# A change to a kernel

A Trainium2 kernel in raw Bass. Each change is traced through the code before it is run; then its result is given, and at the end why.

## The inputs

From the reference program:

~~~python
D_MODEL = 1024
BATCH = 1
SEQ = 256
DEPTH = 2
POOL_GROUPS = 4
POOL_GROUP_DIM = 128
POOL_WIDTH = POOL_GROUPS * POOL_GROUP_DIM
POOL_WINDOWS = (2, 4, 8, 16)
LRU_HEADS = 10
LRU_HEAD_DIM = 128
LRU_WIDTH = LRU_HEADS * LRU_HEAD_DIM
CONV_WIDTH = 4
LRU_C = 8.0
D_FF = 2816
EPS = 1e-6
IN_WIDTH = POOL_WIDTH + 2 * LRU_WIDTH + 2 * D_MODEL
GRID_W = 64
CTX_LEN = 256
N_MIXERS = 2
RMS_EPS = 1e-6
RW_HEAD = 64
RW_WIDTH = D_MODEL
RW_HEADS = RW_WIDTH // RW_HEAD
W_LORA = 64
A_LORA = 64
RW_IN_COLS = 4 * RW_WIDTH + 2 * (W_LORA + A_LORA)
RW_MIX_COLS = 3 * RW_WIDTH + 2 * (W_LORA + A_LORA)
GN_EPS = 64e-5
DA_HEADS = 8
DA_HEAD = 64
DA_VHEAD = 2 * DA_HEAD
DA_QW = DA_HEADS * 2 * DA_HEAD
DA_VW = DA_HEADS * DA_VHEAD
DA_GW = DA_VW
DA_IN_COLS = 2 * DA_QW + DA_VW + DA_GW
SUBLN_EPS = 1e-5
ROPE_THETA = 10000.0
ROPE_FREQS = DA_HEAD // 4
Q_BLOCK = 128
N_A = (DEPTH + 1) // 2
N_B = DEPTH // 2
_drawn_inputs = setup_inputs
def setup_inputs(seed=0):
    out = dict(first_inputs(seed))
    for name, value in second_inputs(seed + 1).items():
        if name != "x":
            out[name + "_2"] = value
    return out
def setup_inputs(seed=0):
    import zlib
    import numpy as np
    out = dict(_drawn_inputs(seed))
    spreads = {}
    factors = {'norm_ffn1': 4.375,
     'norm_mix': 3.768,
     'pool_b': 6.376,
     'conv_b': 3.109,
     'lru_b_a': 8.0,
     'lru_b_x': 8.0,
     'norm_ffn2': 5.512,
     'final_norm': 2.673,
     'norm_g_2': 6.323,
     'rw_w2_2': 64.0,
     'rw_a0_2': 6.805,
     'rw_a2_2': 7.511,
     'rw_ka_2': 2.861,
     'rw_gn_g_2': 64.0,
     'rw_gn_b_2': 64.0,
     'da_qn_2': 64.0,
     'da_kn_2': 64.0,
     'da_lam_2': 5.321,
     'da_subln_2': 64.0,
     'rw_kk_2': 8.0}
    for name, (base, spread) in spreads.items():
        noise = np.random.default_rng([zlib.crc32(name.encode()), seed]).standard_normal(out[name].shape)
        drawn = base * np.exp(spread * noise) if base else spread * noise
        out[name] = jnp.asarray(drawn.astype(out[name].dtype))
    for name, factor in factors.items():
        out[name] = (out[name] * factor).astype(out[name].dtype)
    return out
~~~

## The kernel

This version passes the check below. Parts that the changes do not touch are left out, as marked.

~~~python
import math
import numpy as np
import concourse.bass as bass
from concourse import mybir
F32 = mybir.dt.float32
ALU = mybir.AluOpType
ACT = mybir.ActivationFunctionType
AX_X = mybir.AxisListType.X
P = 128
D = 1024
DC = D // P
T = 256
# ... lines 13 to 40 left out
PAIRS = D // (2 * HEAD)
# ... lines 42 to 49 left out
TURNS = PAIRS * GROUPS
# ... lines 51 to 134 left out
    def __init__(self, after=None, follow=None, **lanes):
# ... lines 136 to 208 left out
                    o.add((lay, ffn, "down", unit, "second"), "dve")
            if f == FFNS - 1 and i == CONTEXT_AFTER:
                o.add(("context", "mean_square"), "act")
    for lay in range(LAYERS):
        feed_forward(lay, "ffn1", 2 * lay)
        for h in range(LH):
            o.add((lay, "u_lru", h), "dve")
            if h == 0:
                o.add((lay, "mix", "mean_square"), "act")
        for g in range(PG):
            o.add((lay, "u_pool", g), "dve")
        for h in range(LH):
            o.add((lay, "u_gelu", h), "dve")
            if h == MOD_TILE_GELU:
                o.add(("mod", tile_of_mixer(lay)), "dve")
        for h in range(LH):
            o.add((lay, "gate_a", h), "act")
            o.add((lay, "gate_x", h), "act")
        o.add(("mod", tile_of_mixer(lay) + 1), "dve")
        for m in range(2 * DC):
            o.add((lay, "g_logit", m), "dve")
            if m < PG:
                o.add((lay, "pool_mix", m), "dve")
        for name in ("pool_up", "lru_up", "w_out"):
            for m in range(DC):
                o.add((lay, name, m), "dve")
        feed_forward(lay, "ffn2", 2 * lay + 1)
    first = o.lane_place[(LAYERS - 1, "ffn2", "down", 0, "first")][1]
    for i, bank in enumerate((3, 4, 1, 2, 0, 6, 7, 5)):
        o.banks["main"][(first + i) % BANKS] = bank
    return o
FIRST = first_order()
RKV_UNITS = 3 * DC // 2
KK_AFTER = {DC // 2 + 1 + i: (2 * i, 2 * i + 1) for i in range(PAIRS // 2)}
FINAL_AFTER = 1
UNIT_BANKS = ("p16", "p7", "p23", "p45")
def second_a_order():
    o = Order(FIRST, follow={"late": "main", "side": "main"}, main=(0, 1, 2, 5, 6, 7), late=(), side=())
    o.add(("x", "mean_square"), "act")
    for m in (4 * DC, 4 * DC + 1):
        o.add(("rw_in", m), "act")
    for u in range(RKV_UNITS):
        for bank in UNIT_BANKS:
            o.add(("rkv", u, bank), "dve")
        if u == FINAL_AFTER:
            o.add(("final", "mean_square"), "act")
        for n in KK_AFTER.get(u, ()):
            o.add(("kk_sums", n), "act")
    left = [o.bank(name) for name in o.in_lane["main"]]
    for lane, banks in (("late", (0, 1, 2, 5)), ("side", (6, 7))):
        o.banks[lane] = sorted(banks, key=lambda bank: len(left) - 1 - left[::-1].index(bank))
    for m in range(3 * DC, 4 * DC):
        if m < 3 * DC + 2:
            kind = "wa"[m - 3 * DC]
            o.add((kind, 0, 0), "act", "side")
            o.add((kind, 0, 1), "act", "side")
        o.add(("rw_in", m), "act", "late")
        if m == 3 * DC + 1:
            o.add(("kk_norm", 0), "dve", "side")
    for d in range(2):
# ... lines 269 to 275 stand in the diff
    if place in ("bk_turned", "v_turned", "kv"):
        return [(place, q, "act")] if inside else []
    names = []
    if place == "middle":
        if q == 0:
            names += [("w", 1, 0, "act"), ("w", 1, 1, "act")]
        if g == 0 and ahead:
            names += [("kk_norm", pair + 1, "dve")]
        if g == 1 and inside:
            names += [("bonus", pair, "dve")]
        if g == 3 and behind:
            names += [("o_norm", pair - 1, "dve")]
    if place == "end":
        if g == 0 and ahead:
            names += [("a", pair + 1, 0, "act"), ("a", pair + 1, 1, "act")]
        if g == 1 and behind:
            names += [("o_mean", pair - 1, "dve")]
        if g == 2 and behind:
            names += [("o_var", pair - 1, "act")]
        if g == 3 and pair + 2 < PAIRS:
            names += [("w", pair + 2, 0, "act"), ("w", pair + 2, 1, "act")]
    return names
def scan_order():
    o = Order(SECOND_A, main=(6, 7))
    for q in range((PAIRS + 1) * GROUPS):
        for place in PLACES:
            for *name, by in scan_tiles(q, place):
                o.add(tuple(name), by)
    return o
SCAN = scan_order()
ITEMS = tuple(("k", h) for h in range(DA_HEADS)) + tuple(("q", h) for h in range(DA_HEADS))
HALVES = 2 * DA_HEADS
def second_b_order():
    o = Order(SCAN, main=(2, 3, 4, 5, 0, 1, 6), values=(7,))
    for m in range(DC):
        o.add(("rw_out", m), "dve", "values" if m == DC - 1 else "main")
    o.add(("da_mean_square", 0), "act")
    o.add(("da_mean_square", 1), "act")
    for i, item in enumerate(ITEMS):
        o.add(item, "act")
        if i >= 1:
            o.add(("mean_square", i - 1), "act")
        if i >= 2:
            o.add(("turned", i - 2), "dve")
    last = len(ITEMS) - 1
    o.add(("mean_square", last), "act")
    o.add(("turned", last - 1), "dve")
    o.add(("v", 0), "act", "values")
    o.add(("turned", last), "dve")
    o.add(("lam",), "act")
    o.add(("v_turned", 0), "act")
    for i in range(HALVES):
        o.add(("scores", i, 0), "act")
        o.add(("scores", i, 1), "act")
        if i >= 1:
            o.add(("probs_turned", i - 1), "act")
        if i >= 2 and i % 2 == 0:
            o.add(("v_turned", i // 2), "act")
        if i >= HALVES - 2:
            o.add(("g", i - HALVES + 2), "act")
# ... lines 336 to 346 left out
    for i in range(1, HALVES):
        behind = [("probs_turned", i - 1)] + ([("v_turned", i // 2)] if i % 2 == 0 else [])
# ... lines 349 to 541 left out
def build(nc, weights, ada_in, x_in, p1_in, lam_in, const_in, ctx_in, p2_in, c_in, lora_in, lam_vec_in, out):
# ... lines 543 to 720 left out
    with nc.Block() as block:
        @block.sync
        def _(sp):
# ... lines 724 to 735 left out
            for i in range(SECOND_B_SLOTS):
                r = (RING_SHIFT + i) % RING
                if i == 0:
                    sp.wait_ge(s.act_taken, SCAN.taken(("bk_turned", TURNS - GROUPS - 1)))
                elif i == 1:
                    sp.wait_ge(s.os_full, STEPS * (PAIRS - 1))
                elif i == 2:
                    sp.wait_ge(s.act_taken, SCAN.taken(("bk_turned", TURNS - 1)))
                elif i == 3:
                    sp.wait_ge(s.os_full, STEPS * PAIRS)
                elif i == 4:
                    sp.wait_ge(s.act_taken, SCAN.taken(("v_turned", TURNS - 1)))
# ... lines 748 to 755 left out
        def _(pe):
# ... lines 757 to 981 left out
            def first_gram(q):
                pair, g = divmod(q, GROUPS)
                b = pair % 2
                if g == 0:
                    pe.wait_ge(s.pair_ready, pairs_ready(pair, 1))
                    if pair == 0 and q == 0:
                        pe.wait_ge(s.first_backward_ready, 1)
                if q >= 2:
                    pe.wait_ge(s.xy_taken[q % 2], level_count(q - 2, LEVELS - 1))
                for u in range(4):
                    jj, d = divmod(u, 2)
                    for h in range(2):
                        alpha = ar[halves[h], b, d, 2 * g + jj, 0:CHUNK]
                        beta = bk[halves[h], b, d, 2 * g + jj, 0:CHUNK]
                        mm_(ps_first[q % 2][halves[h], 0, u, :], alpha, beta, start=True, stop=True)
                        mm = mm_(ps_first[q % 2][halves[h], 1, u, :], beta, alpha, start=True, stop=True)
                mm.then_inc(s.first_gram_full, 1)
            def stacked_gram(q):
                pair, g = divmod(q, GROUPS)
                b = pair % 2
                if q >= 1:
                    pe.wait_ge(s.gram_taken, q)
                for u in range(4):
                    jj, d = divmod(u, 2)
                    for h in range(2):
                        mm = mm_(stack_at[h][:, u, :], bk[halves[h], b, d, 2 * g + jj, :], ar[halves[h], b, d, 2 * g + jj, :],
                                 start=True, stop=True)
                mm.then_inc(s.stack_full, 1)
            def turned_bk(q):
                pair, g = divmod(q, GROUPS)
                out_ = st.bank(("bk_turned", q), 512)
# ... lines 1013 to 1016 left out
            def turned_v(q):
# ... lines 1018 to 1020 left out
                out_ = st.bank(("v_turned", q), 512)
# ... lines 1022 to 1061 left out
            def side(q, place):
                for name in scan_tiles(q, place):
                    kind, n = name[0], name[1]
                    name = name[:-1]
                    out_ = st.bank(name, T2)
                    if kind == "kv":
                        pe.wait_ge(s.gram_taken, q + 1)
                        pe.wait_ge(s.act_taken, SCAN.taken(("v_turned", q)))
                        for u in range(4):
                            jj, d = divmod(u, 2)
                            for h in range(2):
                                mm = mm_(out_[halves[h], u * HEAD:(u + 1) * HEAD], gram_at(q % 2, jj, d, h)[HEAD:P, 0:CHUNK],
                                         uv[HEAD:P, q % 2, u, h * HEAD:(h + 1) * HEAD], start=True, stop=True)
                    elif kind == "kk_norm":
                        mm = spread(out_, kk_root[:, n, :, :])
                    elif kind in ("w", "a"):
                        mm = low_rank(out_, *name)
                    elif kind == "o_mean":
                        pe.wait_ge(s.o_summed, n + 1)
                        mm = mm_(out_, mean_of_head, rkv[:, DC + n, :], start=True, stop=True)
                    elif kind == "o_var":
                        pe.wait_ge(s.o_squared, n + 1)
                        token_sums(out_, kk_sq)
                        continue
                    elif kind == "o_norm":
                        pe.wait_ge(s.o_inverse, n + 1)
                        mm = spread(out_, o_root)
                    elif kind == "bonus":
                        pe.wait_ge(s.bonus_in, n + 1)
                        mm = mm_(out_, same_head, tmp2, start=True, stop=True)
                    mm.then_inc(s.bank_full, 1)
# ... lines 1093 to 1097 left out
                    pe.wait_ge(s.o_taken, k)
                for d in range(2):
                    for h in range(2):
                        mm = mm_(ps_z[halves[h], d, :], ar[halves[h], pair % 2, d, 2 * g + jj, 0:CHUNK],
                                 s_state[halves[h], d, :], start=True, stop=True)
                mm.then_inc(s.z_full, 1)
            def solve(k):
                q, jj = divmod(k, 2)
                if jj == 0:
                    pe.wait_ge(s.xy_taken[q % 2], level_count(q, LEVELS - 1))
                pe.wait_ge(s.z_taken, k + 1)
                for d in range(2):
                    for h in range(2):
                        mm = mm_(ps_u[h][:, d, :], y_done[halves[h], q % 2, 2 * jj + d, :],
                                 z_buf[halves[h], 0, d * HEAD:(d + 1) * HEAD], start=True, stop=True)
                mm.then_inc(s.u_full, 1)
            def out_and_state(k):
                q, jj = divmod(k, 2)
                pair, g = divmod(q, GROUPS)
                par = q % 2
                pe.wait_ge(s.u_taken, k + 1)
                for d in range(2):
                    for h in range(2):
                        mm_(ps_o[halves[h], d, :], s_state[halves[h], d, :], ar[halves[h], pair % 2, d, 2 * g + jj, CHUNK:],
                            start=True, stop=False)
                for d in range(2):
                    for h in range(2):
                        mm_(ps_o[halves[h], d, :], uv[:, par, 2 * jj + d, h * HEAD:(h + 1) * HEAD],
                            gram_at(par, jj, d, h)[:, CHUNK:], start=False, stop=True)
                for d in range(2):
                    for h in range(2):
                        cols = slice(h * HEAD, (h + 1) * HEAD)
                        mm = mm_(ps_s[halves[h], d, :], bk_t[:, par, 2 * jj + d, cols], uv[:, par, 2 * jj + d, cols],
                                 start=True, stop=True)
                mm.then_inc(s.os_full, 1)
            pe.wait_ge(s.lora_in, 4)
            pe.wait_ge(s.lora_loaded, 16)
            for i, kind in enumerate("wa"):
                for d in range(2):
                    low_rank(st.bank((kind, 0, d), T2), kind, 0, d).then_inc(s.bank_full, 1)
                rw_in(3 * DC + i)
            pe.wait_ge(s.kk_inverse, 1)
            spread(st.bank(("kk_norm", 0), T2), kk_root[:, 0, :, :]).then_inc(s.bank_full, 1)
            for m in range(3 * DC + 2, 3 * DC + 6):
                rw_in(m)
            first_gram(0)
            rw_in(4 * DC - 2)
            lower_product(0, 1)
            last_gate = st.bank(("rw_in", 4 * DC - 1), T2)
            for kc in range(DC):
                if kc == DC // 2:
                    next_inverse(0, 1)
                mm = st.piece(last_gate, h2[:, kc, :], kc == 0, kc == DC - 1)
            mm.then_inc(s.bank_full, 1)
            lower_product(0, 2)
            assert st.k == SECOND_A_FROM * SLOT_TILES + SECOND_A_TILES
            st.finish(SECOND_A_FROM + SECOND_A_SLOTS)
            st.start(SCAN)
            first_gram(1)
            next_inverse(0, 2)
# ... lines 1158 to 1178 stand in the diff
                if k >= 0:
                    state_product(k + 1)
                lower_product(q, 5)
                if ahead:
                    next_inverse(q + 1, 1)
# ... lines 1184 to 1189 stand in the diff
                    out_and_state(k + 1)
# ... lines 1191 to 1197 stand in the diff
            def rw_out(pieces):
                for kc, m in pieces:
                    pe.wait_ge(s.y_ready, kc + 1)
                    mm = sb.piece(psum[:, SECOND_B.bank(("rw_out", m)), :], gate[:, kc, :], kc == 0, False)
                    if sb.to_release:
                        mm.then_inc(s.slot_used, sb.to_release)
                        sb.to_release = 0
            def some(n, pieces):
                part, pieces[:n] = pieces[:n], []
                rw_out(part)
            pe.wait_ge(s.xy_taken[1], level_count(TURNS - 1, LEVELS - 1))
            pe.wait_ge(s.gram_taken, TURNS)
            pieces = [(kc, m) for kc in range(DC - 1) for m in range(4)]
            for k in (2 * TURNS - 2, 2 * TURNS - 1):
                state_product(k)
                some(4, pieces)
                solve(k)
                some(4, pieces)
                out_and_state(k)
                some(4, pieces)
            some(4, pieces)
            pe.wait_ge(s.s_updated, 2 * TURNS + 1)
            pieces = [(kc, m) for kc in range(DC - 1) for m in (4, 5)]
            side(TURNS + 1, "end")
            some(4, pieces)
            side(TURNS + 2, "end")
            some(4, pieces)
            side(TURNS + 3, "middle")
            some(6, pieces)
            pe.wait_ge(s.dve_taken, SCAN.taken(("o_norm", PAIRS - 1)))
            pe.wait_ge(s.act_taken, SCAN.taken(("o_var", PAIRS - 1)))
            some(14, [(kc, m) for kc in range(DC - 1) for m in (6, 7)])
            pe.wait_ge(s.y_ready, DC)
            mean_squares = [psum[:, SECOND_B.bank(("da_mean_square", c)), 0:T] for c in range(2)]
            def squares_of(m):
                for c in range(2):
                    if m == 0:
                        sb.bank(("da_mean_square", c))
                    pe.wait_ge(s.out_squared, 2 * m + c + 1)
                    mm = mm_(mean_squares[c], mean_of_d, sq2[:, m, c * T:(c + 1) * T], start=(m == 0), stop=(m == DC - 1))
                    if m == DC - 1:
                        mm.then_inc(s.bank_full, 1)
            for m in range(DC):
                mm = sb.piece(psum[:, SECOND_B.bank(("rw_out", m)), :], gate[:, DC - 1, :], False, True)
                mm.then_inc(s.bank_full, 1)
                if m >= 2:
                    squares_of(m - 2)
            squares_of(DC - 2)
            squares_of(DC - 1)
            def mean_square_of(i):
                pe.wait_ge(s.squared, i + 1)
                n = T2 if ITEMS[i][0] == "k" else T
                mm_(sb.bank(("mean_square", i), n), mean_of_head, squares[:, i % 2, 0:n],
                    start=True, stop=True).then_inc(s.bank_full, 1)
            def turned(i):
                kind, h = ITEMS[i]
                pe.wait_ge(s.scaled, i + 1)
                src = k_all[:, h, T:T2] if kind == "k" else q_all[:, h, :]
                mm_(sb.bank(("turned", i)), c_view("rope_turn"), src, start=True, stop=True).then_inc(s.bank_full, 1)
            at = sb.k
# ... lines 1258 to 1292 left out
            def turned_v_of(h):
                pe.wait_ge(s.act_taken, SECOND_B.taken(("v", h)))
                out_ = sb.bank(("v_turned", h), T2)
# ... lines 1296 to 1385 left out
        def _(act):
# ... lines 1387 to 1510 left out
                                         scale=p2_col("kk", n)).then_inc(s.kk_squared, 1)
                if u == RKV_UNITS - 2:
                    act.wait_ge(s.act_taken, SECOND_A.taken(("kk_sums", PAIRS - 1)))
                    nc.scalar.activation(kk_root, kk_root, ACT.Sqrt, bias=eps[:, 1:2]).then_inc(s.kk_rooted, 1)
                if u == RKV_UNITS - 1:
                    act.wait_ge(s.mixed, 2)
                    act.wait_ge(s.lora_zeroed, 1)
                    for i in range(2):
                        for d, rows in enumerate((slice(0, HEAD), slice(HEAD, P))):
                            nc.scalar.activation(lora_of[rows, i, d, :], lora_lo[rows, i, :],
                                                 ACT.Copy if i else ACT.Tanh).then_inc(s.lora_in, 1)
            def take_gate(m):
                act.wait_ge(s.bank_full, SECOND_A.full(("rw_in", m)))
                nc.scalar.activation(gate[:, m - 3 * DC, :], psum[:, SECOND_A.bank(("rw_in", m)), :],
                                     ACT.Silu).then_inc(s.act_taken, 1)
            def scan_tile(*name):
                order = SECOND_A if name in SECOND_A.place else SCAN
                act.wait_ge(s.bank_full, order.full(name))
                return psum[:, order.bank(name), :]
            def exponentials(n, d):
                act.wait_ge(s.decays_summed, 2 * n + d + 1)
                w_ = w_of(n)[:, d, :]
                nc.scalar.activation(prod[d][:, :, 1:], w_.rearrange("p (j t) -> p j t", t=CHUNK), ACT.Exp, scale=-1.0)
                nc.scalar.activation(p_end[:, n % 2, d, :], w_[:, CHUNK - 1::CHUNK], ACT.Exp,
                                     scale=-1.0).then_inc(s.ends_taken, 1)
                act.wait_ge(s.ends_taken, 2 * n + d + 1)
                nc.scalar.activation(w_, w_, ACT.Exp).then_inc(s.products_ready, 1)
            def take_gates(kind, n):
                if kind == "w" and n >= 1:
                    act.wait_ge(s.bonus_in, n)
                i, dst, scale, bias = (0, w_of(n), DECAY / 2, eps[:, 4:5]) if kind == "w" else (1, a_of(n), 0.5, eps[:, 5:6])
                order = SCAN if n else SECOND_A
                for d in range(2):
                    src = scan_tile(kind, n, d).rearrange("p (s t) -> p s t", s=2)
                    if d == 1:
                        src = src[:, :, ::-1]
                    at = (2 * i + d) * DC + n
                    nc.scalar.activation(dst[:, d, :].rearrange("p (s t) -> p s t", s=2), src, ACT.Tanh,
                                         scale=0.5, bias=half_b[:, at:at + 1]).then_inc(s.act_taken, 1)
                act.wait_ge(s.act_taken, order.taken((kind, n, 1)))
                nc.scalar.activation(dst, dst, ACT.Identity, scale=scale, bias=bias).then_inc(s.wa_ready, 1)
            def reverse_values(n):
                nc.scalar.activation(v_rev[:, n % 2, CHUNK:].rearrange("p (s t) -> p s t", s=2),
                                     rkv[:, 2 * DC + n, :].rearrange("p (s t) -> p s t", s=2)[:, :, ::-1],
                                     ACT.Copy).then_inc(s.reversed_ready, 1)
            def side_head(q):
                pair, g = divmod(q, GROUPS)
                n = pair + 1
                if g == 0 and n < PAIRS:
                    reverse_values(n)
                if g == 1 and n < PAIRS:
                    exponentials(n, 0)
                if g == 2 and pair >= 1:
                    act.wait_ge(s.dve_taken, SCAN.taken(("o_mean", pair - 1)))
                    nc.scalar.activation(kk_sq, rkv[:, DC + pair - 1, :], ACT.Square).then_inc(s.o_squared, 1)
                if g == 3 and pair >= 1:
                    src = scan_tile("o_var", pair - 1)[:, 0:8].rearrange("p (c h) -> p c h", h=2)
                    if pair >= 2:
                        act.wait_ge(s.dve_taken, SCAN.taken(("o_norm", pair - 2)))
                    nc.scalar.activation(o_root, src, ACT.Sqrt, bias=eps[:, 2:3],
                                         scale=1.0 / HEAD).then_inc(s.act_taken, 1)
            def side_middle(q):
                pair, g = divmod(q, GROUPS)
                if q == 0:
                    take_gates("w", 1)
                if g == 1 and pair + 1 < PAIRS:
                    exponentials(pair + 1, 1)
            def side_tail(q):
                names = scan_tiles(q, "end")
                for kind in ("w", "a"):
                    if names and names[0][0] == kind:
                        take_gates(kind, names[0][1])
            def take_inverse(q, level):
                b = q % 2
                act.wait_ge(s.xy_full[b], level_count(q, level))
                if level < LEVELS - 1:
                    ins = nc.scalar.activation(xy[:, b, :, :, :], ps_xy[b], ACT.Copy)
                else:
                    ins = nc.scalar.activation(y_done[:, b, :, :], ps_xy[b][:, 1, :, :], ACT.Copy)
                ins.then_inc(s.xy_taken[b], 1)
            def take_turned_bk(q):
                src = scan_tile("bk_turned", q)
                nc.scalar.activation(bk_t[:, q % 2, :, :], src.rearrange("p (u t) -> p u t", u=4),
                                     ACT.Copy).then_inc(s.act_taken, 1)
            def take_turned_v(q):
                src = scan_tile("v_turned", q)
                nc.scalar.activation(uv[CHUNK:P, q % 2, :, :], src[CHUNK:P, :].rearrange("p (u t) -> p u t", u=4),
                                     ACT.Copy).then_inc(s.act_taken, 1)
            def take_kv(q):
                src = scan_tile("kv", q)
                nc.scalar.activation(kv_buf[q % 2], src[:, 0:4 * HEAD], ACT.Copy).then_inc(s.act_taken, 1)
            def take_u(k):
                q, jj = divmod(k, 2)
                act.wait_ge(s.u_full, k + 1)
                for h, (bank, at) in enumerate(U_BANKS):
                    ins = nc.scalar.activation(
                        uv[0:CHUNK, q % 2, 2 * jj:2 * jj + 2, h * HEAD:(h + 1) * HEAD],
                        psum[0:CHUNK, bank, at:at + P].rearrange("p (u t) -> p u t", u=2), ACT.Copy, scale=-1.0)
                ins.then_inc(s.u_taken, 1)
            def take_o(k):
                q, jj = divmod(k, 2)
                pair, g = divmod(q, GROUPS)
                act.wait_ge(s.os_full, k + 1)
                if g == 0 and jj == 0 and pair >= 1:
                    act.wait_ge(s.o_summed, pair)
                at = (2 * g + jj) * CHUNK
                nc.scalar.activation(o_dir[:, :, at:at + CHUNK], psum[:, 0:2, 128:192],
                                     ACT.Copy).then_inc(s.o_taken, 1)
            act.wait_ge(s.x_moved, DC)
            take_gates("w", 0)
            take_gates("a", 0)
            act.wait_ge(s.slot_used, LAST_PART_LEFT)
            for d in range(2):
                exponentials(0, d)
            act.wait_ge(s.mixed, 3 * DC + 2)
            reverse_values(0)
            take_gate(3 * DC)
            take_gate(3 * DC + 1)
            for m in range(3 * DC + 2, 4 * DC - 1):
                take_gate(m)
            take_inverse(0, 1)
            take_gate(4 * DC - 1)
            take_inverse(0, 2)
            for q in range(TURNS):
                ahead, k = q + 1 < TURNS, 2 * (q - 1)
                side_head(q)
                if k >= 0:
                    take_u(k)
                take_inverse(q, 3)
                take_turned_bk(q)
# ... lines 1641 to 1659 stand in the diff
            for q in range(TURNS, TURNS + GROUPS):
                side_head(q)
                side_middle(q)
                side_tail(q)
            def tile_b(*name, n=T2):
                act.wait_ge(s.bank_full, SECOND_B.full(name))
                return psum[:, SECOND_B.bank(name), 0:n]
            for m in range(DC):
                act.wait_ge(s.ctx_added, m + 1)
                nc.scalar.activation(sq2[:, m, 0:T], xx[:, m, 0:T], ACT.Square).then_inc(s.out_squared, 1)
                act.wait_ge(s.dve_taken, SECOND_B.taken(("rw_out", m)))
                nc.scalar.activation(sq2[:, m, T:], xx[:, m, T:], ACT.Square).then_inc(s.out_squared, 1)
            def root_of(c):
                nc.scalar.activation(norm_buf[:, c * T:(c + 1) * T], tile_b("da_mean_square", c, n=T), ACT.Sqrt,
                                     bias=eps[:, 0:1]).then_inc(s.act_taken, 1)
            root_of(0)
            root_of(1)
            for c in range(2):
                for m in range(DC):
                    act.wait_ge(s.h_scaled, (1 + c) * DC + m + 1)
                    part = h2[:, m, c * T:(c + 1) * T]
                    nc.scalar.activation(part, part, ACT.Identity, bias=mod[:, 1, m, c:c + 1]).then_inc(s.h_ready, 1)
            def root_of_item(i):
                n = T2 if ITEMS[i][0] == "k" else T
                src = tile_b("mean_square", i, n=n)
                if i >= 2:
                    act.wait_ge(s.scaled, i - 1)
                nc.scalar.activation(norms[:, i % 2, 0:n], src, ACT.Sqrt, bias=eps[:, 0:1]).then_inc(s.act_taken, 1)
            for i, (kind, h) in enumerate(ITEMS):
                x_all, n = (k_all, T2) if kind == "k" else (q_all, T)
                src = tile_b(kind, h, n=n)
                nc.scalar.activation(squares[:, i % 2, 0:n], src, ACT.Square).then_inc(s.squared, 1)
                nc.scalar.activation(x_all[:, h, :], src, ACT.Copy).then_inc(s.act_taken, 1)
                if i >= 1:
                    root_of_item(i - 1)
            root_of_item(len(ITEMS) - 1)
            def take_v(h):
                nc.scalar.activation(v_feat[:, h % 2, :], tile_b("v", h), ACT.Copy).then_inc(s.act_taken, 1)
            def take_v_turned(h):
                nc.scalar.activation(v_tok[:, h, :, :], tile_b("v_turned", h).rearrange("p (c e) -> p c e", c=4),
                                     ACT.Copy).then_inc(s.act_taken, 1)
            def take_probs_turned(i):
                h, qb = divmod(i, 2)
                nc.scalar.activation(probs_t[:, h % 2, :, qb * P:(qb + 1) * P],
                                     tile_b("probs_turned", i).rearrange("p (c q) -> p c q", c=4),
                                     ACT.Copy).then_inc(s.act_taken, 1)
            def take_g(h):
                nc.scalar.activation(g_all[:, h, :], tile_b("g", h, n=T), ACT.Copy).then_inc(s.act_taken, 1)
            def square_o(h):
                act.wait_ge(s.dve_taken, SECOND_B.taken(("o", h)))
                nc.scalar.activation(squares[:, h % 2, 0:T], attn[:, h, :], ACT.Square).then_inc(s.o_squared2, 1)
            def take_o_sums(h):
                nc.scalar.activation(o_sums[:, h, :], tile_b("o_sums", h, n=2), ACT.Copy).then_inc(s.act_taken, 1)
            take_v(0)
            nc.scalar.activation(lam_cols[:, 2:4], tile_b("lam", n=2), ACT.Exp, scale=float(D)).then_inc(s.act_taken, 1)
            take_v_turned(0)
            for i in range(HALVES):
                if i >= 4 and i % 2 == 0:
                    take_o_sums(i // 2 - 2)
                if i >= 1:
# ... lines 1720 to 1749 left out
        def _(pool):
# ... lines 1751 to 1857 left out
            for q in range((PAIRS + 1) * GROUPS):
                pair, g = divmod(q, GROUPS)
                n, was = pair + 1, pair - 1
                ahead, behind = n < PAIRS, was >= 0
                if g == 1:
# ... lines 1863 to 1866 left out
                    if ahead:
# ... lines 1868 to 1870 left out
                if g == 2 and ahead:
# ... lines 1872 to 1879 left out
        def _(dve):
# ... lines 1881 to 2234 left out
            def side_middle(q):
                pair, g = divmod(q, GROUPS)
                if g == 0 and pair < PAIRS - 1:
                    dve.wait_ge(s.pair_ready, pairs_ready(pair, 1))
                    scale_keys(pair + 1, SCAN)
                if g == 1 and 0 <= pair < PAIRS:
                    name = ("bonus", pair)
                    take2(SCAN, tt(rkv[:, pair, :], full2(SCAN, name), rkv[:, 2 * DC + pair, :], ALU.mult), name)
                if g == 3 and pair >= 1:
                    name = ("o_norm", pair - 1)
                    o_ = rkv[:, DC + pair - 1, :]
                    ins = stt(o_, o_, p2_col("gn_g", pair - 1), full2(SCAN, name), ALU.mult, ALU.mult)
                    take2(SCAN, ins, name)
# ... lines 2248 to 2250 left out
                    dve.wait_ge(s.act_taken, SCAN.taken(("o_var", pair - 1)))
                    nc.vector.reciprocal(o_root, o_root).then_inc(s.o_inverse, 1)
            sum_decays(0)
            dve.wait_ge(s.x_moved, DC)
            scale_keys(0, SECOND_A)
            direction(0, 1, dve, tt, ts, link, scratch)
            def mask(name, n=4):
                return c_view(name).unsqueeze(1).to_broadcast([P, n, CONST[name].shape[1]])
            at = C_AT["minus_below0"]
            assert C_AT["minus_above0"] == at + CHUNK
            minus_pairs = const[:, at:at + 2 * CHUNK].rearrange("p (i t) -> p i t", i=2).unsqueeze(2)\
                .to_broadcast([P, 2, 4, CHUNK])
            def begin_inverse(q):
                b = q % 2
                dve.wait_ge(s.first_gram_full, q + 1)
                xy_, lt_ = xy[:, b, :, :, :], lt_all[:, b, :, :]
                tt(xy_, ps_first[b], minus_pairs, ALU.mult)
                link(tt(lt_, ps_first[b][:, 1, :, :], mask("minus_earlier"), ALU.mult))
                xy_ = xy_.rearrange("p i u t -> p (i u) t")
                tt(xy_, xy_, mask("one", 8), ALU.add)
                tt(lt_, lt_, mask("one"), ALU.add).then_inc(s.inverse_begun[b], 1)
            def mask_lower(q, level):
                b = q % 2
                dve.wait_ge(s.t_full[b], level_count(q, level))
                tt(t_low[:, b, :, :], ps_t[b], mask(f"below{level}"), ALU.mult).then_inc(s.t_masked[b], 1)
            def mask_stack(q, h):
                dve.wait_ge(s.stack_full, q + 1)
                if q == 0:
                    dve.wait_ge(s.bonus_in, 1)
                ins = tt(gram[:, q % 2, :, h, :], psum[:, STACK_BANKS[h], :].rearrange("p (u t) -> p u t", u=4),
                         mask("writes_before"), ALU.mult)
                if h == 1:
                    ins.then_inc(s.gram_taken, 1)
            def take_z(k):
                dve.wait_ge(s.z_full, k + 1)
                q, jj = divmod(k, 2)
                if jj == 0:
                    dve.wait_ge(s.act_taken, SCAN.taken(("kv", q)))
                tt(z_buf[:, 0, :], psum[:, 1, 0:P], kv_buf[q % 2][:, jj * P:(jj + 1) * P], ALU.add).then_inc(s.z_taken, 1)
            def update_state(k):
                q, jj = divmod(k, 2)
                pair, g = divmod(q, GROUPS)
                step = 2 * g + jj
                dve.wait_ge(s.o_taken, k + 1)
                if step == STEPS - 1:
                    nc.vector.memset(s_state, 0.0).then_inc(s.s_updated, 1)
                    return
                link(tt(s_state, psum[:, 0, 384:512].rearrange("p (u t) -> p u t", u=2), s_state, ALU.add))
                tt(s_state, s_state, p_end[:, pair % 2, :, step:step + 1].to_broadcast([P, 2, HEAD]),
                   ALU.mult).then_inc(s.s_updated, 1)
            begin_inverse(0)
            mask_lower(0, 1)
            mask_lower(0, 2)
            begin_inverse(1)
            for q in range(TURNS):
                ahead, k = q + 1 < TURNS, 2 * (q - 1)
                side_head(q)
                if k >= 0:
                    take_z(k)
                mask_lower(q, 3)
# ... lines 2311 to 2324 stand in the diff
                if q % GROUPS == 0 and q // GROUPS + 1 < PAIRS:
                    sum_decays(q // GROUPS + 1)
                if ahead:
                    mask_lower(q + 1, 2)
                if k >= 0:
                    update_state(k + 1)
            for k in (2 * TURNS - 2, 2 * TURNS - 1):
                take_z(k)
                update_state(k)
            for q in range(TURNS, TURNS + GROUPS):
                side_head(q)
                invert_deviation(q)
                side_middle(q)
            def tile_b(*name, n=T2):
                return full2(SECOND_B, name, n)
            def take_b(ins, *name, wait=True):
                take2(SECOND_B, ins, name, wait)
            link(ts(subln, p2_col("subln", 0), 1.0 - LAM_INIT, None, ALU.mult))
            tt(lam_cols[0:HEAD, 0:2], lam_vec[0:HEAD, 0::2], lam_vec[0:HEAD, 1::2], ALU.mult).then_inc(s.lam_in, 1)
            def add_gated(m, c):
                part = slice(c * T, (c + 1) * T)
                return stt(xx[:, m, part], psum[:, SECOND_B.bank(("rw_out", m)), part], mod[:, 0, 2 * DC + m, c:c + 1],
                           xx[:, m, part], ALU.mult, ALU.add)
            for m in range(DC):
                dve.wait_ge(s.bank_full, SECOND_B.full(("rw_out", m)))
                add_gated(m, 0).then_inc(s.ctx_added, 1)
                take_b(add_gated(m, 1), "rw_out", m, wait=False)
            dve.wait_ge(s.dve_taken, SECOND_B.taken(("rw_out", DC - 1)))
            for c in range(2):
                part = slice(c * T, (c + 1) * T)
                dve.wait_ge(s.act_taken, SECOND_B.taken(("da_mean_square", c)))
                link(nc.vector.reciprocal(norm_buf[:, part], norm_buf[:, part]))
                dve.wait_ge(s.gains_ready, 2)
                for m in range(DC):
                    stt(h2[:, m, part], xx[:, m, part], gain[:, 1, m, c:c + 1], norm_buf[:, part], ALU.mult,
                        ALU.mult).then_inc(s.h_scaled, 1)
            rope_cos, rope_sin = c_view("rope_cos"), c_view("rope_sin")
            for i in range(len(ITEMS) + 1):
                if i < len(ITEMS):
                    kind, h = ITEMS[i]
                    x_all, n = (k_all, T2) if kind == "k" else (q_all, T)
                    dve.wait_ge(s.act_taken, SECOND_B.taken(("mean_square", i)))
                    norm = norms[:, i % 2, 0:n]
                    link(nc.vector.reciprocal(norm, norm))
                    stt(x_all[:, h, :], x_all[:, h, :], p2_col(kind + "n", 0), norm, ALU.mult,
                        ALU.mult).then_inc(s.scaled, 1)
                if i >= 1:
                    kind, h = ITEMS[i - 1]
                    x_ = k_all[:, h, T:T2] if kind == "k" else q_all[:, h, :]
                    src = tile_b("turned", i - 1, n=T)
                    take_b(tt(turned_sin, src, rope_sin, ALU.mult), "turned", i - 1)
                    link(tt(x_, x_, rope_cos, ALU.mult))
                    tt(x_, x_, turned_sin, ALU.add).then_inc(s.turned_in, 1)
                    dve.wait_ge(s.turned_in, i)
            dve.wait_ge(s.act_taken, SECOND_B.taken(("lam",)))
            link(tt(lam_cols[:, 4:5], lam_cols[:, 3:4], lam_cols[:, 2:3], ALU.subtract))
            link(ts(lam_cols[:, 5:6], lam_cols[:, 4:5], LAM_INIT, None, ALU.subtract))
            def take_output(h):
                take_b(nc.vector.tensor_copy(attn[:, h, :], tile_b("o", h, n=T)), "o", h, wait=False)
            for i in range(HALVES):
# ... lines 2385 to 2493 left out
~~~

## The check

Each version is built for the chip and then run in the instruction-level simulator with its race detector on. The run must end, and the outputs must be finite and agree with the reference within bounds. A version can fail by a data race, a semaphore race, a deadlock, NaN or inf, wrong values, a read of memory that it has not written, or a refusal by the build. The simulator fills memory that was never written with NaN and refuses most reads of bytes that still belong to an earlier tile.

## Change 1, to the kernel above

~~~diff
--- before.py
+++ after.py
@@ -269,7 +269,7 @@
         o.take_earlier(("a", 0, d), [("rw_in", 3 * DC)])
     return o
 SECOND_A = second_a_order()
-PLACES = ("bk_turned", "v_turned", "middle", "end", "kv")
+PLACES = ("bk_turned", "v_turned", "middle", "kv", "end")
 def scan_tiles(q, place):
     pair, g = divmod(q, GROUPS)
     inside, ahead, behind = 0 <= pair < PAIRS, pair + 1 < PAIRS, pair >= 1
@@ -1158,21 +1158,21 @@
             st.all_banks_empty(SCAN)
             for q in range(TURNS):
                 ahead, k = q + 1 < TURNS, 2 * (q - 1)
+                if ahead and q >= 1:
+                    first_gram(q + 1)
                 if k >= 0:
                     state_product(k)
                 lower_product(q, 3)
-                if ahead and q >= 1:
-                    first_gram(q + 1)
+                stacked_gram(q)
                 if k >= 0:
                     solve(k)
                 next_inverse(q, 3)
-                stacked_gram(q)
                 turned_bk(q)
                 turned_v(q)
+                side(q, "middle")
                 lower_product(q, 4)
                 if k >= 0:
                     out_and_state(k)
-                side(q, "middle")
                 next_inverse(q, 4)
                 if ahead:
                     lower_product(q + 1, 1)
@@ -1184,6 +1184,7 @@
                 if k >= 0:
                     solve(k + 1)
                 next_inverse(q, 5)
+                side(q, "kv")
                 if ahead:
                     lower_product(q + 1, 2)
                 if k >= 0:
@@ -1191,7 +1192,6 @@
                 side(q, "end")
                 if ahead:
                     next_inverse(q + 1, 2)
-                side(q, "kv")
             sb = PeStream(nc, pe, ring, psum, s)
             sb.start(SECOND_B)
             sb.weights_from(landed_before, RING_SHIFT)
@@ -1641,19 +1641,19 @@
                 take_turned_v(q)
                 if k >= 0:
                     take_o(k)
+                take_inverse(q, 4)
                 side_middle(q)
-                take_inverse(q, 4)
                 if ahead:
                     take_inverse(q + 1, 1)
                 if k >= 0:
                     take_u(k + 1)
                 take_inverse(q, 5)
+                take_kv(q)
                 if k >= 0:
                     take_o(k + 1)
-                side_tail(q)
                 if ahead:
                     take_inverse(q + 1, 2)
-                take_kv(q)
+                side_tail(q)
             for k in (2 * TURNS - 2, 2 * TURNS - 1):
                 take_u(k)
                 take_o(k)
@@ -2311,14 +2311,14 @@
                 invert_deviation(q)
                 if ahead and q >= 1:
                     begin_inverse(q + 1)
+                mask_stack(q, 0)
                 mask_lower(q, 4)
-                mask_stack(q, 0)
+                mask_stack(q, 1)
                 if k >= 0:
                     update_state(k)
-                mask_stack(q, 1)
-                side_middle(q)
                 if ahead:
                     mask_lower(q + 1, 1)
+                side_middle(q)
                 mask_lower(q, 5)
                 if k >= 0:
                     take_z(k + 1)
~~~

### Trace

1. Hunks in diff order.
- `PLACES`: "kv" moves ahead of "end", so the tile numbering on banks 6 and 7 and the `act_taken` counts change.
- PE loop, first hunk: `first_gram(q + 1)` moves to the head, `stacked_gram(q)` before `solve(k)`, and `side(q, "middle")` before `lower_product(q, 4)`. Touched: `ps_first`, stack banks, banks 6/7, `first_gram_full`, `stack_full`, `bank_full`.
- PE, next two hunks: `side(q, "kv")` moves to just after `next_inverse(q, 5)`, ahead of `side(q, "end")`.
- ACT: `take_inverse(q, 4)` now precedes `side_middle(q)`; `take_kv` moves up; `side_tail` moves last.
- DVE: both `mask_stack` calls move earlier; `side_middle` moves after `mask_lower(q + 1, 1)`.

2. `PLACES` against the engines. PE now issues bk_turned, v_turned, middle, kv, end. ACT takes bk_turned, v_turned, `side_middle`, `take_kv`, `side_tail`. `o_var` is taken in the next turn's `side_head`, after kv and before the next bk_turned. The numbering agrees with both programs' order for the ACT tiles, so this hunk closes.

3. `first_gram(q + 1)` at the head. For q = 1 it is `first_gram(2)`: it waits `xy_taken[0]` for `level_count(0, LEVELS - 1)`, the last inverse of turn 0. ACT takes that in turn 0 through `take_inverse(q, 5)`, if level 5 is the last, as the loop shows. For q = 3 it is also `pair_ready` of pair 1, whose producers are partly left out (the pool block). In the printed DVE loop `side_head(q)` stands ahead of the waits on this turn's PE work. No failure follows from printed lines.

4. `stacked_gram(q)` before `solve(k)`. It waits `gram_taken` ≥ q, given by `mask_stack(q - 1, 1)` a turn earlier. `mask_stack(q, 0)` overwrites `gram[q % 2]`, last read by turn q-2's `out_and_state`, which PE issued in turn q-1. Per the Trainium skill's TensorE page, matmuls start and complete in program order, so `stack_full` covers those reads. DVE's earlier `mask_stack` waits only on `stack_full`; closed.

5. Can `side(q, "middle")` run before `lower_product(q, 4)` while ACT empties its tiles only after `take_inverse(q, 4)`? First trip, q = 0: pair 0, g 0. `scan_tiles(0, "middle")` gives ("w", 1, 0, "act"), ("w", 1, 1, "act") from `if q == 0`, then ("kk_norm", 1, "dve") from `if g == 0 and ahead`. That is three tiles in a row.
The lane is `Order(SECOND_A, main=(6, 7))`: two banks. Each tile asks `st.bank(name, T2)`, where T2 is 512 columns (`src` is split in s = 2 blocks of T = 256), a whole 2 KiB bank.

6. Run turn 0 by hand, k = -2, so the k-parts are skipped.
PE: `lower_product(0, 3)`, `stacked_gram(0)`, `next_inverse(0, 3)`, bk_turned and v_turned fill the two banks. w(1,0) and w(1,1) then take both banks again once ACT has copied bk_turned and v_turned. kk_norm(1) needs one of those banks, so `st.bank` must see a w tile taken.
ACT: `take_inverse(0, 3)`, `take_turned_bk(0)`, `take_turned_v(0)`, then `take_inverse(0, 4)`, which does `act.wait_ge(s.xy_full[b], level_count(q, level))` for level 4. Only after that does `side_middle(0)` run `take_gates("w", 1)`, whose Tanh instructions are what increment `act_taken` for the w tiles.

7. Who raises `xy_full[0]` to level 4? `next_inverse(0, 4)` on PE, which stands after `side(q, "middle")` and `lower_product(q, 4)`. PE is stopped at kk_norm inside that `side`. PE waits for ACT to take w(1,0); ACT waits for PE's `next_inverse(0, 4)`. The cycle is closed.

8. Could a bank rule escape it? The body of `st.bank` is left out, but three untaken full-bank tiles cannot fit two banks, whatever the rotation. Not waiting would overwrite w before ACT reads it. Formerly ACT ran `side_middle` before `take_inverse(q, 4)`, so the w tiles were taken with no need of level 4. DVE cannot break the cycle: `mask_lower(0, 4)` itself waits on PE's `lower_product(0, 4)`.

9. Later turns. At q = 4 the middle has one tile, kk_norm, needing bk_turned's bank, taken before `take_o(k)`. At q = 1 bonus and at q = 7 o_norm are single tiles too. Only turn 0 is caught.

10. `side(q, "kv")` earlier: it waits `gram_taken` ≥ q+1, given by `mask_stack(q, 1)` ahead of `mask_lower(q, 5)`, and v_turned's take; both precede. Closed.

11. Ranking: the cycle at turn 0 between kk_norm(1)'s bank and `take_inverse(0, 4)` is met first and does not depend on timing. The forecast is a hang in the first scan turn.

Verdict before the run: it deadlocks (chance of passing: 4 in 100).

### Result

The version deadlocked.

~~~text
DeadlockException: Deadlock detected!
simulate(): machine quiescent with 42 timeline(s) still parked — deadlock:
  core 0 I-16097: parked on SemWait { wait: SyncWait { sync_type: semaphore, id: 200, ant_name: Some("xy_full_0"), wait_mode: sem_ge_imm, wait_value: Some(4), wait_reg: None }, receive_overhead_ns: 8 }
  core 0 I-18163: parked on SemWait { wait: SyncWait { sync_type: semaphore, id: 112, ant_name: Some("dve_taken"), wait_mode: sem_ge_imm, wait_value: Some(406), wait_reg: None }, receive_overhead_ns: 8 }
  core 0 I-22895: parked on SemWait { wait: SyncWait { sync_type: semaphore, id: 196, ant_name: Some("t_full_0"), wait_mode: sem_ge_imm, wait_value: Some(4), wait_reg: None }, receive_overhead_ns: 7 }
  core 0 I-487: parked on SemWait { wait: SyncWait { sync_type: semaphore, id: 113, ant_name: Some("act_taken"), wait_mode: sem_ge_imm, wait_value: Some(187), wait_reg: None }, receive_overhead_ns: 0 }
  core 0 I-6908: parked on SemWait { wait: SyncWait { sync_type: semaphore, id: 113, ant_name: Some("act_taken"), wait_mode: sem_ge_imm, wait_value: Some(74), wait_reg: None }, receive_overhead_ns: 29 }
[cut]
~~~

## Trying a fix

Steps 5 to 7 found this cycle: `xy_full_0` at 4 is ACT's `take_inverse(0, 4)`, `t_full_0` at 4 DVE's `mask_lower(0, 4)`, and `act_taken` at 74 likely PE at `kk_norm`. The repair can empty turn 0's w tiles before level 4; restoring ACT's order does so.

~~~diff
--- before.py
+++ after.py
@@ -1642,6 +1642,6 @@
                 if k >= 0:
                     take_o(k)
+                side_middle(q)
                 take_inverse(q, 4)
-                side_middle(q)
                 if ahead:
                     take_inverse(q + 1, 1)
~~~

ACT now empties both w banks with no need of level 4, so PE gets a bank for `kk_norm` and reaches `lower_product(0, 4)`. No count changes: the swapped calls raise separate semaphores, and the tile order still agrees with `PLACES`. The moved `kv` and DVE's later `side_middle` close by hand, since each bank's earlier tile is taken first. The remaining risk lies in left-out bank layouts and in `pair_ready` for the earlier `first_gram`. Chance of passing: 84 in 100.

The patched version passed the check.

The run confirms that emptying turn 0's w tiles before level 4 cures the deadlock, and that no second fault shows in the simulator; the patched version was not run on a chip. The swap gives up one part of the change: `take_inverse(q, 4)` no longer precedes `side_middle(q)`, so the `exponentials(pair + 1, 1)` of the turns with `g == 1` is also moved back. Moving only `take_gates("w", 1)` ahead of the level-4 wait would keep that part. The forecast's bank reasoning rests partly on the left-out `st.bank`.

## Why change 1 failed

The rule, from the code, is that a tile reusing a bank must not stand ahead of work that the engine emptying that bank awaits before it empties it. Before the change ACT's `side_middle(q)` preceded `take_inverse(q, 4)`, which protected these lines. A chip would hang too: the Trainium skill's page on debugging hangs lists unsatisfiable semaphore waits as a cause (not run).

The trace in hindsight. The trace's forecast was right, and steps 5 to 7 decided it.

One clause is false: step 4 says that DVE's earlier `mask_stack` "waits only on `stack_full`", but at q = 0 it also waits for `bonus_in` ≥ 1. That wait played no part, since DVE had passed it when it parked at `mask_lower(0, 4)`.

Step 3 rested partly on left-out producers of `pair_ready` and on level 5 being the last; the wait that step 6 gives `st.bank` stands in its unprinted body. The patched version keeps the PE, DVE and `PLACES` hunks and passed, so the reorderings judged safe in steps 3, 4 and 10 raise no further failure in the simulator. The patched run does not by itself test step 9's claim that only turn 0 is caught, because the swap restores ACT's order of `side_middle(q)` and `take_inverse(q, 4)` in every turn.

To carry over. When tiles on a shared bank lane are issued earlier on one engine, or taken later on another, count the tiles of each turn, the first included, against the lane's banks. Then check that the engine emptying them waits, before it empties them, on nothing the issuer does after the blocked tile.
